# A change to a kernel

A Trainium2 kernel in raw Bass. Each change is traced through the code before it is run; then its result is given, and at the end why.

## The inputs

From the reference program:

~~~python
D_MODEL = 1024
BATCH = 1
SEQ = 256
DEPTH = 2
N_A_LAYERS = DEPTH // 2
N_B_LAYERS = DEPTH - N_A_LAYERS
DN_HEADS = 8
DN_HEAD_DIM = D_MODEL // DN_HEADS
DN_WIDTH = DN_HEADS * DN_HEAD_DIM
CONV_K = 4
DN_CHUNK = 64
DA_HEADS = 8
DA_HEAD_DIM = D_MODEL // (2 * DA_HEADS)
DA_V_DIM = 2 * DA_HEAD_DIM
DA_QK_WIDTH = 2 * DA_HEADS * DA_HEAD_DIM
DA_WIDTH = DA_HEADS * DA_V_DIM
Q_BLOCK = 128
N_GROUPS = 4
EXPERTS_PER_GROUP = 8
N_EXPERTS = N_GROUPS * EXPERTS_PER_GROUP
TOP_K = 2
EXPERT_FF = D_MODEL // 2
MOE_BLOCK = 128
ALPHA = (2 * DEPTH) ** 0.25
BETA_INIT = (8 * DEPTH) ** -0.25
LN_EPS = 1e-5
RMS_EPS = 1e-6
DEPTH_2 = 4
N_MIXERS = 3
ALPHA_2 = (2.0 * DEPTH_2) ** 0.25
BETA = (8.0 * DEPTH_2) ** -0.25
HEAD_NORM_EPS = 1e-6
HGRN_EXPAND = 128
HGRN_HEADS = D_MODEL // HGRN_EXPAND
HGRN_DK = HGRN_EXPAND
HGRN_DV = D_MODEL // HGRN_HEADS
HGRN_CHUNK = 64
MLSTM_HEADS = 8
MLSTM_DV = D_MODEL // MLSTM_HEADS
MLSTM_DQK = MLSTM_DV // 2
MLSTM_CONV = 4
MLSTM_CHUNK = 64
def setup_inputs(seed=0):
    out = dict(first_inputs(seed))
    for name, value in second_inputs(seed + 1).items():
        if name != "x":
            out[name + "_2"] = value
    return out
def setup_inputs(seed=0):
    import zlib
    import numpy as np
    out = dict(_drawn_inputs(seed))
    spreads = {}
    factors = {'a_norm_w': 6.704,
     'b_lambda': 6.588,
     'b_subln_w': 5.939,
     'hgrn_norm_w_2': 8.0,
     'hgrn_lb_logits_2': 5.995,
     'mlstm_norm_w_2': 22.124,
     's5_a_re_2': 64.0,
     's5_a_im_2': 64.0,
     's5_log_dt_2': 64.0,
     's5_b_re_2': 64.0,
     's5_b_im_2': 64.0,
     's5_c_re_2': 64.0,
     's5_c_im_2': 64.0}
    for name, (base, spread) in spreads.items():
        noise = np.random.default_rng([zlib.crc32(name.encode()), seed]).standard_normal(out[name].shape)
        drawn = base * np.exp(spread * noise) if base else spread * noise
        out[name] = __import__('jax').numpy.asarray(drawn.astype(out[name].dtype))
    for name, factor in factors.items():
        out[name] = (out[name] * factor).astype(out[name].dtype)
    return out
~~~

## The kernel

This version passes the check below. Parts that the changes do not touch are left out, as marked.

~~~python
import math
from contextlib import ExitStack
import numpy as np
import concourse.bass as bass
from concourse import mybir
F32 = mybir.dt.float32
F32R = mybir.dt.float32r
BF16 = mybir.dt.bfloat16
I16 = mybir.dt.int16
I32 = mybir.dt.int32
ALU = mybir.AluOpType
ACT = mybir.ActivationFunctionType
AX = mybir.AxisListType
P = 128
T = 256
TT = T // P
D = 1024
KT = D // P
# ... lines 19 to 33 left out
UNIT = KT * COLS
FT = COLS // P
GLU_LN = (5, 7, 9, 11)
# ... lines 37 to 56 left out
    def next(self):
        self.n += 1
        return self.n
def tiles_of(table, n, reader):
    return [(table, i, reader) for i in range(n)]
def build(nc, W, out):
    ctx = ExitStack()
    with ctx:
        jobs = Jobs()
        sems, counts = {}, {}
        def sem(name):
            if name not in sems:
                sems[name] = ctx.enter_context(nc.semaphore(name))
            return sems[name]
# ... lines 71 to 75 left out
        act_step, dve_step, pool_step = sem("act_step"), sem("dve_step"), sem("pool_step")
        act_steps, dve_steps, pool_steps = Count(), Count(), Count()
        act_took, dve_took, psum_ready = sem("act_took"), sem("dve_took"), sem("psum_ready")
# ... lines 79 to 100 left out
        hT, hT_r = (x.rearrange("p (j t) -> p j t", j=KT) for x in (hT_[:, 0, :], hT_r_[:, :]))
# ... lines 102 to 129 left out
        def scr(b, n=UNIT, at=0):
            flat = scratch[:, :, :].rearrange("p b n -> p (b n)")
            return flat[:, b * UNIT + at:b * UNIT + at + n]
        def scr_r(b, n=UNIT, at=0):
            return scratch_r[b][:, at:at + n]
# ... lines 135 to 166 left out
        def add_out(w, n, c0=0):
# ... lines 168 to 171 left out
            split_units(base, n, (2, 8))
# ... lines 173 to 175 left out
        def split_units(base, n, bufs, goes_on=False):
            for i in range(n):
                before = base + i - len(bufs) if goes_on or i >= len(bufs) else None
                split[base + i] = len(split), scr_r(bufs[i % len(bufs)]), before
        def unit_high(act, n):
            k, hi, before = split[n]
            await_unit(act, n)
            if before is not None:
                act.wait_ge(*used[before])
            act.copy(hi, slot(n)).then_inc(sem("unit_high"), 1)
        def unit_low(dve, n):
            k, hi, _ = split[n]
            dve.wait_ge(sem("unit_high"), k + 1)
            dve.tensor_tensor(slot_r(n), slot(n), hi, ALU.subtract).then_inc(sem("unit_split"), 1)
# ... lines 190 to 199 left out
        def project_channels(pe, stage, name, n, base, src):
            for i in range(n):
                pe.wait_ge(*bank_free(stage, name, i))
                bank = bank_of(stage, name, i).rearrange("p (c t) -> p c t", c=2)
                terms = products(pe, base + i, src)
                for c in range(2):
                    for j in range(KT):
                        for m, (w, x) in enumerate(terms):
                            mm = pe.matmul(bank[:, c, :], w[:, j, c * P:(c + 1) * P], x[:, j, :],
                                           start=(j == 0 and m == 0), stop=(j == KT - 1 and m == len(terms) - 1))
                mm.then_inc(psum_ready, 1)
        def project_tokens(pe, stage, name, which, base, src):
            for i in which:
                pe.wait_ge(*bank_free(stage, name, i))
                bank = bank_of(stage, name, i).rearrange("p (t c) -> p t c", t=TT)
                terms = products(pe, base + i, src)
                for t in range(TT):
                    for j in range(KT):
                        for m, (w, x) in enumerate(terms):
                            mm = pe.matmul(bank[:, t, :], x[:, j, t * P:(t + 1) * P], w[:, j, :],
                                           start=(j == 0 and m == 0), stop=(j == KT - 1 and m == len(terms) - 1))
                mm.then_inc(psum_ready, 1)
        def project_out(pe, base, n, src):
            for i in range(n):
                terms = products(pe, base + i, src)
                for t in range(TT):
                    for j in range(KT):
                        for m, (w, x) in enumerate(terms):
                            mm = pe.matmul(acc[:, t, i * COLS:(i + 1) * COLS], x[:, j, t * P:(t + 1) * P], w[:, j, :],
                                           start=(j == 0 and m == 0), stop=(j == KT - 1 and m == len(terms) - 1))
# ... lines 230 to 238 stand in the diff
            for t in range(TT):
                if n == 0 and t == 0:
                    pe.wait_ge(sem("x_landed"), 16)
                    pe.wait_ge(sem("masks_ready"), 1)
                for q in range(2):
                    if n > 0:
                        pe.wait_ge(sem("ln_done"), LN_PARTS * (n - 1) + 2 * t + q + 1)
                    pe.wait_ge(*bank_free(f"turn{n}", "hT", 2 * t + q))
                    bank = bank_of(f"turn{n}", "hT", 2 * t + q)
# ... lines 248 to 251 left out
        def turn_act(act, n):
            for t in range(TT):
                for q in range(2):
                    act.wait_ge(psum_ready, job(f"turn{n}", "hT", 2 * t + q))
                    bank = bank_of(f"turn{n}", "hT", 2 * t + q)
                    act.copy(hT[:, 4 * q:4 * q + 4, t * P:(t + 1) * P],
# ... lines 258 to 278 stand in the diff
        bn_s = small[:, 0:24].rearrange("p (t c s) -> p t c s", t=TT, c=2)
        mean_var = small[:, 24:28].rearrange("p (t s) -> p t s", t=TT)
        ln_sd = small[:, 28:30]
        ln_rstd = small[:, 30:32]
        def ln_params(pool, n, g, b):
            before, count = {0: ("head_normed", HEAD_NORM["dn"]), 2: ("head_normed", HEAD_NORM["da"]),
                             HG_LN[0]: ("head_normed", HEAD_NORM["hg0"]), ML_TURN: ("head_normed", HEAD_NORM["ml"]),
                             S5_TURN: ("s5_gelu", KT), HG_LN[1]: ("head_normed", HEAD_NORM["hg1"])}.get(n, ("ln_done", LN_PARTS * n))
# ... lines 287 to 289 left out
        def ln_dve(dve, n, alpha, wait_mix, mix=acc, by_tile=True):
# ... lines 291 to 306 left out
            for t in range(TT):
# ... lines 308 to 310 left out
                for x in halves:
                    v.scalar_tensor_tensor(out=h[:, t, x], in0=h[:, t, x], scalar=mean_var[:, t, 0:1], in1=ln_gb[:, 0, x],
                                           op0=ALU.subtract, op1=ALU.mult).then_inc(dve_step, 1)
# ... lines 314 to 323 left out
        glu_hi = {"gate": [scr_r(4), scr_r(0)], "up": [scr_r(5), scr_r(1)], "down": [scr_r(2), scr_r(3)]}
        silu_b = [scr(8, 512), scr(8, 512, 512)]
        hid_lo = [scr_r(8, 512), scr_r(8, 512, 512)]
        hid_hi = [scr_r(8, 512, 1024), scr_r(8, 512, 1536)]
# ... lines 328 to 399 left out
        def glu_high(act, g, kind, s, i=0):
# ... lines 401 to 405 left out
            act.copy(glu_hi[kind][s % 2], slot(n)).then_inc(sem(f"glu_{kind}_high"), 1)
        def glu_low(dve, g, kind, s, i=0):
# ... lines 408 to 410 left out
            dve.tensor_tensor(slot_r(n), slot(n), glu_hi[kind][s % 2], ALU.subtract).then_inc(sem(f"glu_{kind}_split"), 1)
# ... lines 412 to 422 left out
        def glu_dve_step(dve, g, s, i=0):
# ... lines 424 to 436 left out
            dve.tensor_tensor(lo, hid, hi, ALU.subtract).then_inc(sem("glu_hid_done"), 1)
# ... lines 438 to 462 left out
        def ffn_src(layer):
            w1, w2 = W["ffn_w_gate_up_2"], W["ffn_w_down_2"]
# ... lines 465 to 591 left out
        def head_norm_dve(dve, key, o, tmp, st, gate, w=None, eps=RMS_EPS, scale=1.0):
# ... lines 593 to 601 left out
            for t, hs in enumerate(halves):
# ... lines 603 to 613 left out
                else:
                    v.tensor_tensor(heads(x), heads(x), w.unsqueeze(1).broadcast_to([P, H, HD]), ALU.mult).then_inc(sem("head_normed"), 1)
# ... lines 616 to 625 left out
        def weigh_gate(pool, gate, w):
            pool.tensor_tensor(gate.rearrange("p (a n) -> p a n", n=HD), gate.rearrange("p (a n) -> p a n", n=HD),
                               w.unsqueeze(1).broadcast_to([P, 2 * H, HD]), ALU.mult).then_inc(sem("gate_weighted"), 1)
# ... lines 629 to 641 left out
        def o_turn_act(act, key):
            base, total = plan[f"{key}_out"]
            unit_high(act, base)
            for i in range(4):
                act.wait_ge(psum_ready, job(key, "oT", i))
                act.copy(oT_part(o_hi, i), bank_of(key, "oT", i).rearrange("p (c t) -> p c t", c=4)).then_inc(sem("o_high"), 1)
            for i in range(1, 4):
                unit_high(act, base + i)
        def o_turn_dve(dve, key):
            base, total = plan[f"{key}_out"]
            for i in range(4):
# ... lines 653 to 656 left out
                dve.tensor_tensor(oT_part(o_lo, i), bank_of(key, "oT", i).rearrange("p (c t) -> p c t", c=4),
                                  oT_part(o_hi, i), ALU.subtract).then_inc(dve_took, 1)
# ... lines 659 to 822 left out
        def dn_act(act):
            a = act
            for i in range(12):
# ... lines 826 to 832 left out
                a.copy(p[:, :, 3:3 + T], bank.rearrange("p (c n) -> p c n", c=2)).then_inc(act_took, 1)
# ... lines 834 to 871 left out
            for i in range(4):
                act.wait_ge(psum_ready, job("dn", "x0", i))
                bank = bank_of("dn", "x0", i)
                a.copy(X[:, 512 * i:512 * (i + 1)], bank).then_inc(act_took, 1)
                act.wait_ge(act_took, act_reads.next())
            for n in range(1, len(LEVELS)):
                for g in range(4):
# ... lines 879 to 882 left out
                    a.copy(T1[:, 512 * g:512 * (g + 1)], bank).then_inc(act_took, 1)
# ... lines 884 to 893 left out
            for name, dst in (("u0", u0), ("S", S_dn), ("u1", u1)):
                for i in range(2):
                    act.wait_ge(psum_ready, job("dn", name, i))
                    bank = bank_of("dn", name, i)
                    a.copy(dst[:, 512 * i:512 * (i + 1)], bank).then_inc(act_took, 1)
# ... lines 899 to 916 left out
        def dn_dve(dve):
# ... lines 918 to 976 left out
            v.tensor_tensor(kd, g_sum, gc[:, 0, :], ALU.subtract).then_inc(sem("dn_kd"), 1)
# ... lines 978 to 997 left out
            v.tensor_tensor(D16, D16, causal[:, :].unsqueeze(1).broadcast_to([P, 16, P]), ALU.mult).then_inc(dve_step, 1)
            dve.wait_ge(dve_step, dve_steps.next())
            B16 = m16(DB)
            v.tensor_tensor(B16, D16, strict[:, :].unsqueeze(1).broadcast_to([P, 16, P]), ALU.mult).then_inc(dve_step, 1)
# ... lines 1002 to 1008 left out
            for i in range(4):
# ... lines 1010 to 1023 left out
                v.tensor_tensor(x4, idb, x4, ALU.subtract).then_inc(sem("dn_xt"), 1)
                dve.wait_ge(sem("dn_xt"), done("dn_xt"))
            for n in range(1, len(LEVELS)):
# ... lines 1027 to 1032 left out
                for g in range(4):
                    x = slice(512 * g, 512 * (g + 1))
                    if n < len(LEVELS) - 1:
                        dve.wait_ge(psum_ready, job("dn", "u", 4 * n + g))
                        bank = bank_of("dn", "u", 4 * n + g)
                        v.tensor_tensor(X[:, x], X[:, x], bank, ALU.subtract).then_inc(dve_took, 1)
# ... lines 1039 to 1041 left out
                    v.tensor_tensor(XT[:, x], XT[:, x], bank, ALU.subtract).then_inc(dve_took, 1)
# ... lines 1043 to 1121 left out
        def route_dve(dve, l):
# ... lines 1123 to 1140 left out
            v.tensor_tensor(r_ge, grp, over(r_gmax, N_GROUPS), ALU.subtract).then_inc(sem("route_shift"), 1)
# ... lines 1142 to 1166 left out
            v.tensor_tensor(r_ex, r_m2, r_m1, ALU.subtract).then_inc(sem("route_shift"), 1)
# ... lines 1168 to 1252 left out
        def expert_src(layer, kind, half, e):
            w1, w2 = W["moe_w13"], W["moe_w2"]
# ... lines 1255 to 1381 left out
        def put_act(act, s, n):
            act.wait_ge(sem(f"{s}_turned"), n * 2 + 2)
            act.copy(put, psum[:, 0, 0:T]).then_inc(sem(f"{s}_put"), 1)
        def y0_act(act, s, n):
            act.wait_ge(sem(f"{s}_down_products"), n * 2 + 2)
            act.copy(moe_y[:, 0:512], psum[:, 2, :]).then_inc(sem(f"{s}_y0"), 1)
# ... lines 1388 to 1432 left out
        def spill_plan_dve(dve, l):
# ... lines 1434 to 1441 left out
            v.tensor_tensor(spill_cmp, count_up[:, 0:SPILL_BLOCKS].unsqueeze(2).broadcast_to([P, SPILL_BLOCKS, N_EXP]),
                            spill_end.unsqueeze(1).broadcast_to([P, SPILL_BLOCKS, N_EXP]), ALU.is_gt).then_inc(dve_step, 1)
# ... lines 1444 to 1450 left out
            v.tensor_tensor(n_spill, spill_end, n_spill, ALU.subtract).then_inc(dve_step, 1)
# ... lines 1452 to 1454 left out
            v.tensor_tensor(place, rank, n_spill.unsqueeze(1).broadcast_to([P, TT, N_EXP]), ALU.add).then_inc(dve_step, 1)
# ... lines 1456 to 1458 left out
            for k, chosen in enumerate((r_e1, r_e2)):
                v.tensor_tensor(r_cum[:, :, 0:N_EXP], chosen, place, ALU.mult).then_inc(dve_step, 1)
                dve.wait_ge(dve_step, dve_steps.next())
                v.tensor_reduce(place_k[:, k, :].unsqueeze(2), r_cum[:, :, 0:N_EXP], AX.X, ALU.add).then_inc(dve_step, 1)
                dve.wait_ge(dve_step, dve_steps.next())
            v.tensor_copy(gate_k[:, 0, :].unsqueeze(2), r_f).then_inc(dve_step, 1)
            dve.wait_ge(dve_step, dve_steps.next())
            v.tensor_tensor(gate_k[:, 1, :].unsqueeze(2), r_f, r_ex, ALU.mult).then_inc(dve_step, 1)
            dve.wait_ge(dve_step, dve_steps.next())
        def spill_pick_dve(dve, s, i):
            v = dve
            shape = [P, 2, TT, P]
            v.tensor_tensor(match, count_up.unsqueeze(1).unsqueeze(1).broadcast_to(shape),
                            place_k.unsqueeze(3).broadcast_to(shape), ALU.is_equal).then_inc(sem(f"{s}_matched"), 1)
# ... lines 1473 to 1475 left out
            v.tensor_tensor(match, match, gate_k.unsqueeze(3).broadcast_to(shape), ALU.mult).then_inc(sem(f"{s}_matched"), 1)
# ... lines 1477 to 1582 left out
        def da_act(act):
# ... lines 1584 to 1590 left out
            for n, (name, dst) in enumerate((("q", da_q), ("k", da_k))):
                for i in range(4):
                    act.wait_ge(psum_ready, job("da", name, i))
                    bank = bank_of("da", name, i)
                    a.copy(dst[:, 512 * i:512 * (i + 1)], bank).then_inc(act_took, 1)
# ... lines 1596 to 1605 left out
            def turned(hd):
                act.wait_ge(psum_ready, job("da", "aT", hd))
                bank = bank_of("da", "aT", hd)
                a.copy(da_aT[hd % 2], bank[:, 0:DA_S]).then_inc(act_took, 1)
# ... lines 1610 to 1628 left out
        def da_dve(dve):
# ... lines 1630 to 1642 left out
            v.tensor_tensor(da_lam[:, 4:5], da_lam[:, 3:4], da_lam[:, 2:3], ALU.subtract).then_inc(dve_step, 1)
# ... lines 1644 to 1646 left out
            for i in range(3, 11):
                unit_low(dve, plan["da_in"] + i)
# ... lines 1649 to 1660 left out
            def mix(hd):
# ... lines 1662 to 1670 left out
                for n, x in enumerate((slice(0, P), slice(P, DA_S))):
# ... lines 1672 to 1686 left out
            for hd in range(H):
                masked(2 * hd)
                masked(2 * hd + 1)
                if hd == 1:
                    unit_low(dve, plan["da_in"] + 11)
# ... lines 1692 to 1694 left out
                    out_of(hd - 2)
            mix(H - 1)
            out_of(H - 2)
# ... lines 1698 to 1704 stand in the diff
        hg_A10, hg_o, hg_tmp = scr(2, D), scr(5), scr(6)
        hg_lb, hg_om = (small[:, 80 + 16 * n:96 + 16 * n].rearrange("p (o h) -> p o h", o=2) for n in range(2))
        hg_e = small[:, 320:352].rearrange("p (l h) -> p l h", l=4)
# ... lines 1708 to 1710 left out
        def declare_hg(o):
# ... lines 1712 to 1717 left out
            t += tiles_of("o", 4, "dve")
            jobs.declare(f"hg{o}", t + declare_head_norm(), EIGHT)
# ... lines 1720 to 1734 stand in the diff
                for c in range(4):
                    m = 4 * g + c
# ... lines 1737 to 1776 left out
                        mm = e.matmul(dst, A16[:, 2 * hd + 1, :], v8[:, 1, hd, :], start=False, stop=True)
                mm.then_inc(psum_ready, 1)
# ... lines 1779 to 1784 stand in the diff
                act.wait_ge(sem("hg_lb_exp"), done("hg_lb_exp"))
            for i in range(4):
# ... lines 1787 to 1790 left out
                act.wait_ge(act_step, act_steps.next())
                a.activation(hg_k[:, x], bank, ACT.Sigmoid, scale=-1.0).then_inc(act_step, 1)
# ... lines 1793 to 1803 stand in the diff
            def projected(name, i):
                dst, f = {"g": (hg_g, ACT.Silu), "v": (hg_v, ACT.Copy)}[name]
# ... lines 1806 to 1819 left out
            for i in range(2):
                act.wait_ge(psum_ready, job(key, "x10", i))
                bank = bank_of(key, "x10", i)
                a.copy(hg_A10[:, 512 * i:512 * (i + 1)], bank).then_inc(act_took, 1)
# ... lines 1824 to 1826 left out
        def hg_pool(pool, o):
            g = pool
            for n in range(N_LV + 1):
                pool.wait_ge(sem("hg_exp"), (N_LV + 1) * o + n + 1)
                if n == 0:
                    pool.wait_ge(*taken(f"hg{o}", "q", 3))
# ... lines 1833 to 1835 left out
                pool.wait_ge(sem("hg_wq"), done("hg_wq"))
            pool.wait_ge(*taken(f"hg{o}", "g", 3))
# ... lines 1838 to 1843 stand in the diff
                dve.wait_ge(dve_step, dve_steps.next())
                v.tensor_tensor(hg_e, lb_log, hg_m.unsqueeze(1).broadcast_to([P, 4, H]), ALU.subtract).then_inc(sem("hg_lb_shift"), 1)
# ... lines 1846 to 1851 left out
                v.tensor_tensor(hg_e, hg_e, hg_s.unsqueeze(1).broadcast_to([P, 4, H]), ALU.mult).then_inc(dve_step, 1)
# ... lines 1853 to 1856 left out
                dve.wait_ge(dve_step, dve_steps.next())
                v.tensor_tensor(hg_lb[:, 1, :], hg_lb[:, 1, :], hg_e[:, 3, :], ALU.add).then_inc(dve_step, 1)
# ... lines 1859 to 1864 stand in the diff
                v.tensor_scalar(hg_lf[:, x], hg_lf[:, x], hg_om[:, o, hd:hd + 1], hg_lb[:, o, hd:hd + 1],
                                       ALU.mult, ALU.add).then_inc(dve_step, 1)
                dve.wait_ge(dve_step, dve_steps.next())
            v.tensor_scalar(hg_mask, hg_lf, HG_TINY, None, ALU.is_lt).then_inc(dve_step, 1)
# ... lines 1869 to 1874 stand in the diff
                if hd < H - 1:
                    last.then_inc(dve_step, 1)
# ... lines 1877 to 1882 stand in the diff
            v.memset(hg_mask, 1.0).then_inc(dve_step, 1)
            dve.wait_ge(dve_step, dve_steps.next())
# ... lines 1885 to 1888 left out
            def exponents(n):
# ... lines 1890 to 1892 left out
                W = hg_W[n % 2]
                if n < N_LV:
                    nb = UNIT // (2 * m)
                    w, b = (x.rearrange("p (b f r) -> p b f r", f=2, r=m) for x in (W, hg_b))
                    ref = b[:, :, 0, m - 1:m].broadcast_to([P, nb, m])
                    if m < 64:
                        v.tensor_tensor(w[:, :, 1, :], b[:, :, 1, :], ref, ALU.subtract).then_inc(dve_step, 1)
# ... lines 1900 to 1903 left out
                    v.tensor_tensor(w[:, :, 0, :], ref, b[:, :, 0, :], ALU.subtract).then_inc(sem("hg_shift"), 1)
# ... lines 1905 to 1907 left out
                end = lambda c: b[:, :, c, 63:64].broadcast_to([P, H, 64])
# ... lines 1909 to 1912 left out
                v.tensor_tensor(w[:, :, 1, :], end(1), b[:, :, 1, :], ALU.subtract).then_inc(dve_step, 1)
                dve.wait_ge(dve_step, dve_steps.next())
                v.tensor_tensor(w[:, :, 0, :], end(0), b[:, :, 0, :], ALU.subtract).then_inc(dve_step, 1)
# ... lines 1916 to 1918 left out
            def k_part(n):
                m = 1 << n
                dve.wait_ge(sem("hg_exp"), (N_LV + 1) * o + n + 1)
                w, k = (x.rearrange("p (b f r) -> p b f r", f=2, r=m)[:, :, 0, :] for x in (hg_W[n % 2], hg_k))
# ... lines 1923 to 1926 left out
            for g in range(4):
                dve.wait_ge(psum_ready, job(key, "d", g))
                bank = bank_of(key, "d", g)
                v.tensor_tensor(A16[:, 4 * g:4 * g + 4, :], bank.rearrange("p (c n) -> p c n", c=4),
                                          ident[:, :].unsqueeze(1).broadcast_to([P, 4, P]), ALU.mult).then_inc(dve_took, 1)
                dve.wait_ge(dve_took, dve_reads.next())
            for n in range(N_LV):
                exponents(n + 1)
                k_part(n)
                pick = level[:, n, :].bitcast(I16).unsqueeze(1).broadcast_to([P, 4, P])
# ... lines 1937 to 1967 left out
        def ml_pe(pe, base):
            e = pe
            wait_turned(pe, ML_TURN)
# ... lines 1971 to 2026 left out
        def ml_act(act):
            a = act
            base = plan["ml_in"]
            a.copy(ml_gate_r[0], ml_gate_w[:, :, :]).then_inc(sem("ml_gate_high"), 1)
# ... lines 2031 to 2081 left out
        def ml_pool(pool):
            g = pool
            pool.wait_ge(sem("ln_done"), LN_PARTS * ML_TURN)
# ... lines 2085 to 2092 left out
            g.tensor_tensor(g3, g3, ml_w.unsqueeze(1).broadcast_to([P, TT, D]), ALU.mult).then_inc(sem("ml_gate"), 1)
            pool.wait_ge(sem("ml_gate"), done("ml_gate"))
        def ml_dve(dve):
# ... lines 2096 to 2105 left out
            v.tensor_tensor(ml_gate_r[1], ml_gate_w[:, :, :], ml_gate_r[0], ALU.subtract).then_inc(sem("ml_gate_low"), 1)
# ... lines 2107 to 2120 left out
            v.tensor_tensor(r_f, r_f, r_x, ALU.subtract).then_inc(dve_step, 1)
            dve.wait_ge(dve_step, dve_steps.next())
            v.tensor_tensor_scan(r_b, ones[0:H, 0:1].broadcast_to([H, T]), r_f, 0.0, ALU.mult, ALU.add).then_inc(dve_step, 1)
            dve.wait_ge(dve_step, dve_steps.next())
            v.tensor_tensor(r_i, r_i, r_b, ALU.subtract).then_inc(dve_step, 1)
# ... lines 2126 to 2152 left out
            for i in range(4):
                dve.wait_ge(psum_ready, job("ml", "M", i))
                bank = bank_of("ml", "M", i)
                for c in range(2):
                    hd = 2 * i + c
                    v.tensor_scalar(ml_D[:, hd, 0:T], bank[:, c * T:(c + 1) * T], ml_aT[:, 0, hd:hd + 1], 0.0,
                                           ALU.subtract, ALU.max).then_inc(dve_step, 1)
                    dve.wait_ge(dve_step, dve_steps.next())
                    last = v.tensor_scalar(ml_D[:, hd, T:ML_S], bank[:, c * T + P:(c + 1) * T], ml_aT[:, 1, hd:hd + 1],
                                           0.0, ALU.subtract, ALU.max)
# ... lines 2163 to 2167 left out
            for i in range(10, 12):
                unit_low(dve, base + i)
            dve.wait_ge(sem("ml_D_exp"), 1)
            diag = ml_D.rearrange("p h (a n) -> p h a n", a=3)
            for n in (0, 2):
                v.tensor_tensor(diag[:, :, n, :], diag[:, :, n, :],
                                       causal[:, :].unsqueeze(1).broadcast_to([P, H, P]), ALU.mult).then_inc(dve_step, 1)
# ... lines 2175 to 2200 left out
        QT = 4
# ... lines 2202 to 2204 left out
        s5_u, s5_BT, s5_CT, s5_y = scr(0), m16(scr(1)), m16(scr(2)), scr(3)
# ... lines 2206 to 2208 left out
        s5_cst = scr(5).rearrange("p (r q n) -> p r q n", r=2, n=P)
        s5_t = scr(7, 2 * S5_TILES * S5_C).rearrange("p (r j c) -> p r j c", r=2, c=S5_C)
# ... lines 2211 to 2217 stand in the diff
        s5 = {k: small[:, 288 + 32 * i:320 + 32 * i] for i, k in enumerate(names)}
        s5_parity = small[:, 700:702]
        s5_pow = sb("s5_pow", [P, 2, 8, S5_TILES])
        s5_ldt = small[:, 704:704 + S5_G]
        s5_pt = [scr(9, 1024).rearrange("p (r a t) -> p r a t", r=2, a=QT),
                 hT[:, 0:4, :].rearrange("p (r a) (b t) -> p r (a b) t", r=2, b=2)]
# ... lines 2224 to 2226 left out
        s5_base = [scr(9, 1024, 1024).rearrange("p (r a t) -> p r a t", r=2, a=S5_TILES),
                   hT[:, 4:8, :].rearrange("p (r a) (b t) -> p r (a b) t", r=2, t=S5_BASE)]
        def declare_s5():
            t = tiles_of("u", 4, "act") + tiles_of("bT", 4, "act") + tiles_of("cT", 4, "act")
            for q in range(KT):
                t += [("bu", QT * q + j, "dve") for j in range(QT)]
# ... lines 2233 to 2236 left out
        def s5_pe(pe, base):
            e = pe
            wait_turned(pe, S5_TURN)
            project_channels(pe, "s5", "u", 4, base, hT_parts(S5_TURN))
# ... lines 2241 to 2253 left out
            pe.wait_ge(*taken("s5", "cT", 3))
            def y_of(q):
# ... lines 2256 to 2267 stand in the diff
                    pe.wait_ge(*bank_free("s5", "bu", QT * q + j))
                    bank = bank_of("s5", "bu", QT * q + j)
                    rows_ = slice(32 * j, 32 * j + 32)
                    for r in range(2):
                        mm = e.matmul(bank[:, r * T:(r + 1) * T], s5_BT[rows_, r * KT + q, :], u8[rows_, q, :],
# ... lines 2273 to 2278 left out
        def s5_act(act):
            a = act
            for i in range(2):
                unit_high(act, plan["s5_in"] + i)
# ... lines 2283 to 2292 left out
            for i in range(4):
                act.wait_ge(psum_ready, job("s5", "u", i))
                bank = bank_of("s5", "u", i)
                a.copy(s5_u[:, 512 * i:512 * (i + 1)], bank).then_inc(act_took, 1)
                act.wait_ge(act_took, act_reads.next())
                if i < 2:
                    unit_high(act, plan["s5_in"] + 2 + i)
            for name, dst in (("bT", s5_BT), ("cT", s5_CT)):
                for i in range(4):
                    act.wait_ge(psum_ready, job("s5", name, i))
                    bank = bank_of("s5", name, i)
                    a.copy(dst[:, 4 * i:4 * i + 4, :], bank.rearrange("p (c n) -> p c n", c=4)).then_inc(act_took, 1)
                    act.wait_ge(act_took, act_reads.next())
            for q in range(KT):
# ... lines 2307 to 2310 left out
                a.copy(s5_oT[0][:, q, :], x).then_inc(sem("s5_high"), 1)
            base = plan["s5_out"][0]
            for i in range(6):
                unit_high(act, base + i)
            for i in range(4):
                if i < 2:
                    unit_high(act, base + 6 + i)
# ... lines 2318 to 2324 left out
        def s5_pool(pool):
            g = pool
            pool.wait_ge(sem("ln_done"), LN_PARTS * (S5_TURN - 1))
            g.dma_start(s5_ldt[:, :], W["s5_log_dt_2"][0].partition_broadcast(P)).then_inc(sem("s5_landed"), 16)
            for r, (b, c) in enumerate((("s5_b_re_2", "s5_c_re_2"), ("s5_b_im_2", "s5_c_im_2"))):
# ... lines 2330 to 2334 left out
            def double(tab, x, k, tiles):
# ... lines 2336 to 2348 left out
                g.tensor_tensor(c1, c1, x0, ALU.subtract).then_inc(pool_step, 1)
# ... lines 2350 to 2358 left out
            for q in range(KT):
# ... lines 2360 to 2363 left out
                if q >= 2:
                    pool.wait_ge(sem("s5_x"), q - 1)
                tab, tiles = s5_tab[q % 2], slice(QT * q, QT * (q + 1))
                for r in range(2):
                    g.tensor_copy(tab[:, r, :, 0:S5_BASE], s5_base[min(q, 1)][:, r, tiles, :]).then_inc(pool_step, 1)
# ... lines 2369 to 2376 left out
        def s5_dve(dve):
# ... lines 2378 to 2398 left out
            v.tensor_scalar(n_, n_, MAGIC, None, ALU.subtract).then_inc(dve_step, 1)
# ... lines 2400 to 2417 left out
            for k in range(7):
# ... lines 2419 to 2424 left out
                v.tensor_tensor(c2, c2, n_, ALU.subtract).then_inc(dve_step, 1)
# ... lines 2426 to 2434 left out
            for i in range(2, 4):
                unit_low(dve, plan["s5_in"] + i)
# ... lines 2437 to 2451 left out
            for dst, x, y, op in ((cr, nr, ni, ALU.add), (ci, ni, nr, ALU.subtract)):
# ... lines 2453 to 2462 left out
            for b in range(2):
                ps = slice(64 * b, 64 * b + 64)
                sh = [64, S5_TILES, S5_C]
                for r, (x, y, op) in enumerate(((cr, ci, ALU.subtract), (ci, cr, ALU.add))):
# ... lines 2467 to 2492 left out
            def low_of(q):
                x = slice(T * q, T * (q + 1))
# ... lines 2495 to 2501 stand in the diff
                for j in range(QT):
                    dve.wait_ge(psum_ready, job("s5", "bu", QT * q + j))
                    bank = bank_of("s5", "bu", QT * q + j)
                    re, im = (bank[:, r * T:(r + 1) * T].unsqueeze(1).broadcast_to([P, 2, T]) for r in range(2))
                    v.tensor_tensor(w[:, :, j, :], re, tab[:, :, j, :], ALU.mult).then_inc(dve_step, 1)
                    dve.wait_ge(dve_step, dve_steps.next())
                    v.tensor_tensor(g[:, :, j, :], im, tab[:, :, j, :], ALU.mult).then_inc(dve_took, 1)
# ... lines 2509 to 2511 left out
                v.tensor_tensor(w[:, 1, :, :], g[:, 0, :, :], w[:, 1, :, :], ALU.subtract).then_inc(dve_step, 1)
                dve.wait_ge(dve_step, dve_steps.next())
                for j in range(QT):
                    mag = s5["mag"][:, QT * q + j:QT * q + j + 1].broadcast_to([P, T])
# ... lines 2516 to 2530 stand in the diff
                if q >= 2:
                    low_of(q - 2)
# ... lines 2533 to 2535 left out
            for i in range(8):
                unit_low(dve, plan["s5_out"][0] + i)
        def s5_mix_dve(dve, t, c):
            x = slice(512 * c, 512 * (c + 1))
            dve.wait_ge(sem(OUT_UNIT), plan["s5_out"][1])
# ... lines 2541 to 2544 left out
        plan = {}
        def plan_out(stage, w, n=4):
            plan[stage] = add_out(w, n)
# ... lines 2548 to 2550 left out
        plan["dn_in"] = add_projection("dn", "qkv", first_w, 0, 12)
# ... lines 2552 to 2559 left out
        plan["da_in"] = add_projection("da", "q", W["b_w_q"][0], 0, 4)
        add_projection("da", "k", W["kv_w"], 0, 4)
        add_projection("da", "v", W["kv_w"], D, 4)
        split_units(plan["da_in"], 12, (4, 8, 9))
# ... lines 2564 to 2568 left out
        def plan_hg(o):
            declare_turn(HG_LN[o])
            declare_hg(o)
# ... lines 2572 to 2577 stand in the diff
        def plan_ffn(n, turn):
            declare_turn(turn)
            ffn[n] = Glu(FF // COLS, ffn_src(n))
        plan_hg(0)
        plan_ffn(0, 5)
        declare_turn(ML_TURN)
        declare_ml()
        w = W["mlstm_w_in_2"][0]
        plan["ml_in"] = add_projection("ml", "qk", w, 0, 4)
        add_projection("ml", "og", w, 2 * D, 4)
        add_projection("ml", "v", w, D, 4)
        split_units(plan["ml_in"], 12, (8, 9))
        plan_out("ml_out", W["mlstm_w_out_2"][0])
        plan_ffn(1, 7)
        declare_turn(S5_TURN)
        declare_s5()
        plan["s5_in"] = add_projection("s5", "u", W["s5_w_in_2"][0], 0, 4)
        split_units(plan["s5_in"], 4, (1, 2))
        plan_out("s5_out", W["s5_w_out_2"][0])
        plan["s5_zb"] = add_projection("s5", "zb", W["s5_w_out_2"][0], D, 4)
        split_units(plan["s5_zb"], 4, (2, 8), goes_on=True)
# ... lines 2599 to 2601 left out
        def wait_out(stage):
            return lambda dve, t, c: dve.wait_ge(sem(OUT_UNIT), plan[stage][1] - 2 + 2 * c)
# ... lines 2604 to 2613 left out
        def _(pool):
# ... lines 2615 to 2618 left out
            for n, (g, b) in enumerate(norms):
                if n == HG_LN[0]:
                    hg_pool(pool, 0)
                if n == ML_TURN:
                    ml_pool(pool)
                if n == S5_TURN:
                    s5_pool(pool)
                if n == HG_LN[1]:
# ... lines 2627 to 2631 left out
        def _(pe):
            def out_of(key):
                for i in range(4):
                    pe.wait_ge(*taken(key, "oT", i))
                project_out(pe, plan[f"{key}_out"][0], 4, (o_hi, o_lo))
# ... lines 2637 to 2662 left out
            turn_pe(pe, S5_TURN)
            s5_pe(pe, plan["s5_in"])
            pe.wait_ge(sem("s5_split"), KT)
            project_out(pe, plan["s5_out"][0], 4, s5_oT)
            project_tokens(pe, "s5", "zb", range(4), plan["s5_zb"], s5_oT)
            turn_pe(pe, 9)
            swiglu(9, ffn[2])
            turn_pe(pe, HG_LN[1])
            hg_pe(pe, 1, plan["hg1_in"])
# ... lines 2672 to 2675 left out
        def _(act):
            def norm(n):
                ln_act(act, n)
                if n + 1 < N_LN:
                    (turn_parts_act if n + 1 in TURN_LO else turn_act)(act, n + 1)
# ... lines 2681 to 2711 left out
        def _(dve):
# ... lines 2713 to 2717 left out
            turn_parts_dve(dve, 2)
            da_dve(dve)
            ln_dve(dve, 2, ALPHA_FIRST, wait_out("da_out"), by_tile=False)
# ... lines 2721 to 2726 stand in the diff
            turn_parts_dve(dve, 5)
            glu_dve(dve, ffn[0])
            ln_dve(dve, 5, ALPHA_SECOND, wait_glu(ffn[0]))
            turn_parts_dve(dve, ML_TURN)
# ... lines 2731 to 2733 left out
            turn_parts_dve(dve, 7)
            glu_dve(dve, ffn[1])
            ln_dve(dve, 7, ALPHA_SECOND, wait_glu(ffn[1]))
            turn_parts_dve(dve, S5_TURN)
            s5_dve(dve)
            glu_ahead_dve(dve, ffn[2])
            ln_dve(dve, 8, ALPHA_SECOND, s5_mix_dve, s5_mix, by_tile=False)
# ... lines 2741 to 2746 stand in the diff
            turn_parts_dve(dve, 11)
            glu_dve(dve, ffn[3])
# ... lines 2749 to 2762 left out
~~~

## The check

Each version is built for the chip and then run in the instruction-level simulator with its race detector on. The run must end, and the outputs must be finite and agree with the reference within bounds. A version can fail by a data race, a semaphore race, a deadlock, NaN or inf, wrong values, a read of memory that it has not written, or a refusal by the build. The simulator fills memory that was never written with NaN and refuses most reads of bytes that still belong to an earlier tile. The race detector takes semaphore waits and drains, with what follows from them, as order. Queue order serves between TensorE's matmuls and transposes, except in the row-tile case below; on another engine it does not order a compute instruction's write after an earlier compute instruction's read, whatever the distance. It also counts as data races, when nothing orders them, two engines on one PSUM bank and 32-partition quadrant, reads included; two matmuls from different row tiles of one tiling mode into one bank and quadrant; and two Pool instructions in which different Q7 cores both read or both write the same 16 partitions, the cores being counted from each operand's start partition. A wait on an engine's compute instruction covers its earlier compute instructions. Most reads of SBUF or PSUM bytes last written under another tensor's name are refused, padding included.

## Change 1, to the kernel above

~~~diff
--- before.py
+++ after.py
@@ -230,9 +230,11 @@
                 mm.then_inc(sem(OUT_UNIT), 1)
         N_LN, LN_PARTS = 12, 2 * TT
         ML_TURN, S5_TURN = 6, 8
-        TURN_LO = {2: 7, ML_TURN: 6, S5_TURN: 8, **{n: 7 for n in GLU_LN}}
+        HG_LN = (4, 10)
+        TURN_LO = {2: 7, ML_TURN: 6, S5_TURN: 8, **{n: 7 for n in GLU_LN + HG_LN}}
         def hT_parts(n):
-            return hT_r, scr_r(TURN_LO[n]).rearrange("p (j t) -> p j t", j=KT)
+            high, low = (scr_r(b).rearrange("p (j t) -> p j t", j=KT) for b in (6, TURN_LO[n]))
+            return (high if n in HG_LN else hT_r), low
         def declare_turn(n):
             jobs.declare(f"turn{n}", tiles_of("hT", 4, "dve" if n in TURN_LO else "act"), FOUR)
         def turn_pe(pe, n):
@@ -258,21 +260,22 @@
                                          bank.rearrange("p (c t) -> p c t", c=4)).then_inc(act_took, 1)
                     act.wait_ge(act_took, act_reads.next())
         def turn_parts_act(act, n):
+            hT_hi = hT_parts(n)[0]
             for i in range(4):
                 t, q = i // 2, i % 2
                 act.wait_ge(psum_ready, job(f"turn{n}", "hT", i))
-                act.copy(hT_r[:, 4 * q:4 * q + 4, t * P:(t + 1) * P],
+                act.copy(hT_hi[:, 4 * q:4 * q + 4, t * P:(t + 1) * P],
                          bank_of(f"turn{n}", "hT", i).rearrange("p (c t) -> p c t", c=4)).then_inc(sem("turn_high"), 1)
                 act.wait_ge(sem("turn_high"), done("turn_high"))
         def turn_parts_dve(dve, n):
-            hT_lo = hT_parts(n)[1]
+            hT_hi, hT_lo = hT_parts(n)
             for i in range(4):
                 t, q = i // 2, i % 2
                 dve.wait_ge(sem("turn_high"), done("turn_high_read"))
                 dve.wait_ge(psum_ready, job(f"turn{n}", "hT", i))
                 dve.tensor_tensor(hT_lo[:, 4 * q:4 * q + 4, t * P:(t + 1) * P],
                                   bank_of(f"turn{n}", "hT", i).rearrange("p (c t) -> p c t", c=4),
-                                  hT_r[:, 4 * q:4 * q + 4, t * P:(t + 1) * P], ALU.subtract).then_inc(dve_took, 1)
+                                  hT_hi[:, 4 * q:4 * q + 4, t * P:(t + 1) * P], ALU.subtract).then_inc(dve_took, 1)
                 dve.wait_ge(dve_took, dve_reads.next())
         def wait_turned(pe, n):
             pe.wait_ge(*taken(f"turn{n}", "hT", 3))
@@ -1698,7 +1701,6 @@
             out_of(H - 1)
             head_norm_dve(dve, "da", da_o, da_tmp, st_h, None, da_norm_w[:, :], scale=1.0 - LAM_INIT)
             o_turn_dve(dve, "da")
-        HG_LN = (4, 10)
         HG_TINY = 2.0 ** -60
         hg_q, hg_k, hg_lf, hg_v, hg_g, hg_b = (scr(n) for n in range(6))
         hg_W, hg_AT, hg_mask = [scr(6), scr(8)], scr(7), scr(9)
@@ -1720,15 +1722,15 @@
         def hg_pe(pe, o, base):
             e, key = pe, f"hg{o}"
             wait_turned(pe, HG_LN[o])
-            project_channels(pe, key, "f", 4, base, hT)
-            project_channels(pe, key, "q", 4, base + 4, hT)
+            project_channels(pe, key, "f", 4, base, hT_parts(HG_LN[o]))
+            project_channels(pe, key, "q", 4, base + 4, hT_parts(HG_LN[o]))
             def project(name, i):
                 project_tokens(pe, key, name, (i,), base + {"g": 8, "v": 12}[name], hT)
+            pe.wait_ge(sem("hg_k"), o + 1)
             for unit in HG_AHEAD:
                 project(*unit)
             q16, k16, A16 = m16(hg_q), m16(hg_k), m16(hg_AT)
             pe.wait_ge(*taken(key, "q", 3))
-            pe.wait_ge(sem("hg_k"), o + 1)
             for g in range(4):
                 pe.wait_ge(*bank_free(key, "d", g))
                 bank = bank_of(key, "d", g)
@@ -1779,6 +1781,9 @@
             o_turn_pe(pe, key, hg_o)
         def hg_act(act, o):
             a, key = act, f"hg{o}"
+            base = plan[f"hg{o}_in"]
+            for i in range(2):
+                unit_high(act, base + i)
             if o == 0:
                 act.wait_ge(sem("hg_lb_shift"), 1)
                 a.activation(hg_e, hg_e, ACT.Exp).then_inc(sem("hg_lb_exp"), 1)
@@ -1793,11 +1798,14 @@
                 act.wait_ge(act_step, act_steps.next())
                 a.copy(hg_b[:, x], bank).then_inc(act_took, 1)
                 act.wait_ge(act_took, act_reads.next())
+                unit_high(act, base + i + 2)
             for i in range(4):
                 act.wait_ge(psum_ready, job(key, "q", i))
                 bank = bank_of(key, "q", i)
                 a.activation(hg_q[:, 512 * i:512 * (i + 1)], bank, ACT.Silu).then_inc(act_took, 1)
                 act.wait_ge(act_took, act_reads.next())
+                if i < 2:
+                    unit_high(act, base + i + 6)
             act.wait_ge(sem("hg_arg"), o + 1)
             a.activation(hg_lf, hg_lf, ACT.Ln).then_inc(sem("hg_log"), 1)
             act.wait_ge(sem("hg_log"), done("hg_log"))
@@ -1838,6 +1846,9 @@
             weigh_gate(pool, hg_g, hg_norm_w[:, o, :])
         def hg_dve(dve, o):
             v, key = dve, f"hg{o}"
+            base = plan[f"hg{o}_in"]
+            for i in range(2):
+                unit_low(dve, base + i)
             if o == 0:
                 lt = lb_log.rearrange("p l h -> p h l")
                 v.tensor_reduce(hg_m, lt, AX.X, ALU.max).then_inc(dve_step, 1)
@@ -1859,6 +1870,10 @@
                 dve.wait_ge(dve_step, dve_steps.next())
                 v.tensor_scalar(hg_om, hg_lb, -1.0, 1.0, ALU.mult, ALU.add).then_inc(dve_step, 1)
                 dve.wait_ge(dve_step, dve_steps.next())
+            v.tensor_tensor(hT[:, :, :], *hT_parts(HG_LN[o]), ALU.add).then_inc(dve_step, 1)
+            dve.wait_ge(dve_step, dve_steps.next())
+            for i in range(2, 6):
+                unit_low(dve, base + i)
             dve.wait_ge(*taken(key, "f", 3))
             for hd in range(H):
                 x = slice(T * hd, T * (hd + 1))
@@ -1869,6 +1884,7 @@
             dve.wait_ge(dve_step, dve_steps.next())
             v.tensor_scalar(hg_lf, hg_lf, HG_TINY, None, ALU.max).then_inc(sem("hg_arg"), 1)
             dve.wait_ge(sem("hg_arg"), done("hg_arg"))
+            unit_low(dve, base + 6)
             for hd in range(H):
                 x = slice(T * hd, T * (hd + 1))
                 last = v.tensor_scalar(hg_k[:, x], hg_k[:, x], hg_om[:, o, hd:hd + 1], None, ALU.mult)
@@ -1877,6 +1893,7 @@
                     dve.wait_ge(dve_step, dve_steps.next())
             last.then_inc(sem("hg_k"), 1)
             dve.wait_ge(sem("hg_k"), done("hg_k"))
+            unit_low(dve, base + 7)
             dve.wait_ge(sem("hg_log"), o + 1)
             v.copy_predicated(hg_lf, hg_mask.bitcast(I32), hg_b).then_inc(dve_step, 1)
             dve.wait_ge(dve_step, dve_steps.next())
@@ -2211,7 +2228,7 @@
         def quad(x):
             return x.rearrange("p (r a t) -> p r a t", r=2, a=QT)
         s5_tab = [quad(scr(4)), quad(scr(5))]
-        s5_w, s5_g, s5_x = quad(scr(6)), quad(scr(7)), [quad(scr(8)), quad(scr(9))]
+        s5_w, s5_g = [quad(scr(6)), quad(scr(8))], [quad(scr(7)), quad(scr(9))]
         s5_oT = [x.rearrange("p (j t) -> p j t", j=KT) for x in (scr_r(0), scr_r(3))]
         s5_sg, s5_mix = (scr(n).rearrange("p (t d) -> p t d", t=TT) for n in (1, 6))
         names = ("dt", "mag", "th", "n", "r", "sin", "half", "den", "cr", "ci", "tmp", "nr")
@@ -2256,12 +2273,13 @@
                 pe.wait_ge(sem("s5_x"), q + 1)
                 pe.wait_ge(*bank_free("s5", "y", q))
                 bank = bank_of("s5", "y", q)
-                x = s5_x[q % 2]
+                w, g = s5_w[q % 2], s5_g[q % 2]
                 for j in range(QT):
                     rows_ = slice(32 * j, 32 * j + 32)
-                    for r in range(2):
-                        mm = e.matmul(bank[rows_, 0:T], s5_CT[:, r * KT + q, rows_], x[:, r, j, :],
-                                      start=(r == 0), stop=(r == 1))
+                    terms = ((0, w[:, 0, j, :]), (0, g[:, 1, j, :]), (1, w[:, 1, j, :]), (1, g[:, 0, j, :]))
+                    for n, (r, x) in enumerate(terms):
+                        mm = e.matmul(bank[rows_, 0:T], s5_CT[:, r * KT + q, rows_], x,
+                                      start=(n == 0), stop=(n == len(terms) - 1))
                 mm.then_inc(psum_ready, 1)
             for q in range(KT):
                 for j in range(QT):
@@ -2495,7 +2513,7 @@
                 dve.wait_ge(sem("s5_high"), q + 1)
                 v.tensor_tensor(s5_oT[1][:, q, :], s5_y[:, x], s5_oT[0][:, q, :], ALU.subtract).then_inc(sem("s5_split"), 1)
             for q in range(KT):
-                tab, w, g, x = s5_tab[q % 2], s5_w, s5_g, s5_x[q % 2]
+                tab, w, g = s5_tab[q % 2], s5_w[q % 2], s5_g[q % 2]
                 dve.wait_ge(sem("s5_table"), q + 1)
                 if q >= 2:
                     dve.wait_ge(psum_ready, job("s5", "y", q - 2))
@@ -2516,15 +2534,13 @@
                     for r in range(2):
                         v.tensor_tensor_scan(g[:, r, j, :], mag, w[:, r, j, :], 0.0, ALU.mult, ALU.add).then_inc(dve_step, 1)
                         dve.wait_ge(dve_step, dve_steps.next())
-                tab2, w2, g2, x2 = (y.rearrange("p r a t -> p r (a t)") for y in (tab, w, g, x))
-                g_re, g_im = (g2[:, r, :].unsqueeze(1).broadcast_to([P, 2, QT * T]) for r in range(2))
-                v.tensor_tensor(x2, g_re, tab2, ALU.mult).then_inc(dve_step, 1)
-                dve.wait_ge(dve_step, dve_steps.next())
-                v.tensor_tensor(w2, g_im, tab2, ALU.mult).then_inc(dve_step, 1)
-                dve.wait_ge(dve_step, dve_steps.next())
-                v.tensor_tensor(x2[:, 0, :], x2[:, 0, :], w2[:, 1, :], ALU.subtract).then_inc(dve_step, 1)
-                dve.wait_ge(dve_step, dve_steps.next())
-                v.tensor_tensor(x2[:, 1, :], x2[:, 1, :], w2[:, 0, :], ALU.add).then_inc(sem("s5_x"), 1)
+                tab2, w2, g2 = (y.rearrange("p r a t -> p r (a t)") for y in (tab, w, g))
+                v.tensor_tensor(w2, g2[:, 0, :].unsqueeze(1).broadcast_to([P, 2, QT * T]), tab2, ALU.mult).then_inc(dve_step, 1)
+                dve.wait_ge(dve_step, dve_steps.next())
+                v.tensor_tensor(g2[:, 0, :], g2[:, 1, :], tab2[:, 0, :], ALU.mult).then_inc(dve_step, 1)
+                dve.wait_ge(dve_step, dve_steps.next())
+                v.scalar_tensor_tensor(out=g2[:, 1, :], in0=g2[:, 1, :], scalar=-1.0, in1=tab2[:, 1, :],
+                                       op0=ALU.mult, op1=ALU.mult).then_inc(sem("s5_x"), 1)
                 dve.wait_ge(sem("s5_x"), done("s5_x"))
                 if q >= 1:
                     y_of(q - 1)
@@ -2572,6 +2588,7 @@
             w = W["hgrn_w_in_2"][o]
             plan[f"hg{o}_in"] = add_projection(f"hg{o}", "f", w, D, 4)
             add_projection(f"hg{o}", "q", w, 0, 4)
+            split_units(plan[f"hg{o}_in"], 8, (8, 3))
             add_projection(f"hg{o}", "g", w, 3 * D, 4)
             add_projection(f"hg{o}", "v", w, 2 * D, 4)
             plan_out(f"hg{o}_out", W["hgrn_w_out_2"][o])
@@ -2721,6 +2738,7 @@
             route_dve(dve, 1)
             experts_dve(dve, moe[1])
             ln_dve(dve, 3, ALPHA_FIRST, wait_experts(moe[1]))
+            turn_parts_dve(dve, HG_LN[0])
             hg_dve(dve, 0)
             glu_ahead_dve(dve, ffn[0])
             ln_dve(dve, 4, ALPHA_SECOND, wait_out("hg0_out"), by_tile=False)
@@ -2741,6 +2759,7 @@
             turn_parts_dve(dve, 9)
             glu_dve(dve, ffn[2])
             ln_dve(dve, 9, ALPHA_SECOND, wait_glu(ffn[2]))
+            turn_parts_dve(dve, HG_LN[1])
             hg_dve(dve, 1)
             glu_ahead_dve(dve, ffn[3])
             ln_dve(dve, 10, ALPHA_SECOND, wait_out("hg1_out"), by_tile=False)
~~~

### Trace

1. Hunks in order.
- `HG_LN` moves up. Turns 4 and 10 join `TURN_LO`, low half in scratch 7, high half in scratch 6 instead of `hT_r`.
- `turn_parts_act` and `turn_parts_dve` take the high view from `hT_parts`.
- `hg_pe`: f and q use the split parts; the `hg_k` wait moves ahead of the `HG_AHEAD` projections.
- `hg_act`: eight `unit_high` calls.
- `hg_dve`: eight `unit_low` calls and an add that rebuilds `hT`.
- S5: `s5_w` is scratch 6/8, `s5_g` is 7/9, `s5_x` is gone. PE accumulates four terms instead of two. The DVE tail has three instructions instead of four.
- `split_units(..., 8, (8, 3))` in the plan; two DVE calls of `turn_parts_dve`.

2. Turn bookkeeping. `declare_turn` now names "dve" as reader for 4 and 10, and the ACT `norm` picks `turn_parts_act` through `TURN_LO`. DVE calls `turn_parts_dve` after ln 3 and after ln 9, where ACT turns n+1. Each call adds four `turn_high` and four `turn_high_read`, so the two running counts keep step across 2, 4, 5, ... Bank i is read by ACT, then by DVE after `turn_high`; ACT is then on another of four banks. No mismatch appears.

3. Is scratch 6 or 7 still in use when turn 4 or 10 writes it? ACT writes after `psum_ready` of the turn, which PE reaches behind all its earlier matmuls and behind `ln_done`. That covers PE reads and earlier DVE work. For turn 10 the preceding GLU keeps its low half in 7, read by PE earlier in the same queue. The MoE buffers before turn 4 are largely left out; the printed chain through ln 3 orders the work that feeds it.

4. Split indices. `split[base + i] = len(split)` numbers by plan order: dn_out, da_in, da_out, hg0 units 0..7, hg0_out, ml_in, and so on; hg1 comes after `s5_zb`. ACT and DVE issue 0..7 before `o_turn_*`, in that order, so `unit_high >= k + 1` matches. The q projection is added directly after f, so base+4..7 are the q units.

5. Buffers of the split: even units in scratch 8, odd in 3.
- First trip: units 0 and 1 have `before` None, so ACT writes 8 and 3 with no wait of their own. ACT has passed the turn's `psum_ready`, so GLU 9's `hid` reads on PE are done and DVE's are behind `ln_done`.
- Middle: `unit_high(base + 2)` after f0 waits for unit 0 used.
- Last: after q1, unit 7 waits for unit 5 used, which q1 is.

6. Could the three engines lock? ACT gives highs 0,1; DVE gives lows 0,1 before the lower-bound work, so PE runs f0 and f1. ACT for o=0 waits `hg_lb_shift`, which DVE issues after lows 0,1, already supplied. ACT's f loop gives highs 2..5; DVE gives lows 2..5 and then waits for f3. DVE sends `hg_arg`, then waits for high 6, which follows q0 (unit 4, low already given). `hg_k` follows, then low 7, whose high follows q1. PE needs low 6 for q2 and low 7 for q3, and only afterwards meets `pe.wait_ge(sem("hg_k"), o + 1)`. ACT's Ln waits `hg_arg`, already sent. No cycle.

7. Does the moved wait cover the rebuilt `hT`? DVE issues `v.tensor_tensor(hT[:, :, :], *hT_parts(HG_LN[o]), ALU.add)` before the `hg_k` increment and waits it on `dve_step`. PE reads `hT` for g and v only after `hg_k`. In the other direction, the add overwrites bytes that PE read in the preceding stage; DVE had waited for this turn's `psum_ready`, issued after those matmuls. The Trainium skill's TensorE page says matmuls complete in program order, so that is enough.

8. When do scratch 6, 7, 8 and 3 change owner inside hg? `hg_W[0]` is 6, `hg_AT` 7, `hg_W[1]` 8, `hg_v` 3. DVE waits `hg_log >= o + 1` before the mask copy, and exponents are defined after it. ACT's Ln comes after ACT took q3, so every f and q matmul has finished reading 6, 7, 8 and 3. `hg_v` is written after a v projection, behind q3 on PE; q3 itself had waited for low 7, so DVE's read of scratch 3 is over too. The exponents call for n=0 is left out, but its definition sits below that wait.

9. S5 arithmetic. After the scans g holds (re, im) and tab is (t0, t1). Old result: re·t0 − im·t1 and re·t1 + im·t0. New: `w2` = (re·t0, re·t1); then g0 = im·t0, with g0's old value already consumed and waited; then g1 = (im·−1)·t1. PE terms: C0 with w0 and g1, giving re·t0 − im·t1; C1 with w1 and g0, giving re·t1 + im·t0. They agree. `start` falls on the first of four and `stop` on the last, per 32-partition quadrant, so each j has its own zero region as the PSUM page describes it.

10. S5 buffer turnover. At q=0 DVE uses 6/7, at q=1 8/9, at q=2 6/7 again after `dve.wait_ge(psum_ready, job("s5", "y", q - 2))`, that is y0, which stands before the j loop. At q=7, 8/9 wait for y5. PE's `s5_x >= q + 1` covers all earlier DVE writes of w and g. Pool's reuse of tab waits `s5_x >= q - 1`; the last tab read now carries that increment.

11. Scratch 9 holds `s5_base[0]` and `s5_pt[0]`. DVE now writes `s5_g[1]` there during q=1's bu loop, earlier than `s5_x[1]` was written, yet after `s5_table >= 2`. Pool's q=0 copy from `s5_base[0]` is before that; from q=1 the printed index is `min(q, 1)`, in `hT`. The choice of `s5_pt` inside the Pool loop is left out and cannot be checked.

12. Scratch 8 now serves q=7 too, and `s5_out` units use (2, 8). ACT reaches those `unit_high` calls after its q=7 copy, which depends on y7 read by DVE, so PE has left 8. `s5_mix` in 6 is written by DVE after the output units. Closed.

13. Operands: the hi/lo inputs of the add are float32r SBUF views, as in `unit_low`, with an fp32 output; the `scalar_tensor_tensor` is all SBUF at partition 0, one quadrant. Legal on VectorE.

14. Weighing: no fault was found. The riskiest new access is PE's read of the DVE-built `hT` in g and v, closed by the moved `hg_k` wait. The remaining doubt is in unprinted lines around `s5_pt` and the MoE scratch. The forecast is a pass.

Verdict before the run: it passes the check (chance of passing: 80 in 100).

### Result

The version passed the check.

## Why change 1 passed

A near version read memory that it had not written, or went out of bounds:

~~~text
RuntimeError: Attempt to read data for sbuf tensor scratch_r7 (id: 29) accessed memory that's potentially conflicting with
  - scratch (line 96, 
~~~

From that version to this one:

~~~diff
--- before.py
+++ after.py
@@ -2739,4 +2739,5 @@
             experts_dve(dve, moe[1])
             ln_dve(dve, 3, ALPHA_FIRST, wait_experts(moe[1]))
+            turn_parts_dve(dve, HG_LN[0])
             hg_dve(dve, 0)
             glu_ahead_dve(dve, ffn[0])
@@ -2759,4 +2760,5 @@
             glu_dve(dve, ffn[2])
             ln_dve(dve, 9, ALPHA_SECOND, wait_glu(ffn[2]))
+            turn_parts_dve(dve, HG_LN[1])
             hg_dve(dve, 1)
             glu_ahead_dve(dve, ffn[3])
~~~

The easiest place to break was the low half of the transposed input. `hT_parts(n)` now gives turns 4 and 10 `scr_r(6)` and `scr_r(TURN_LO[n])`, which is `scr_r(7)`. ACT fills only the high half in `turn_parts_act`; the low half is written by `dve.tensor_tensor(hT_lo[...], ..., ALU.subtract)` inside `turn_parts_dve`. The two added calls, `turn_parts_dve(dve, HG_LN[0])` and `turn_parts_dve(dve, HG_LN[1])`, are what run that write before `hg_dve`.

The near version lacks exactly those two lines. Its message refuses a read of `scratch_r7` because the memory conflicts with `scratch`: the bytes of block 7 were last written under the other name. The rule is the check's own: most reads of bytes last written under another tensor's name are refused. The message does not name the reading instruction. Likely it is the DVE add that rebuilds `hT` from `hT_parts(HG_LN[o])`: the f projection on PE stands behind `wait_turned`, which counts the DVE takes that the missing calls would have made.

With the calls present, `dve_took` from the low write also satisfies `wait_turned`, since `declare_turn` names "dve" as reader. The rebuilt `hT` then reaches PE for g and v behind `pe.wait_ge(sem("hg_k"), o + 1)`, which now stands before the `HG_AHEAD` projections.

On a chip. No chip run of this version is shown, and a pass in the simulator leaves that open.

The trace in hindsight. The forecast was right. Step 2 holds the decisive fact: DVE calls `turn_parts_dve` after ln 3 and after ln 9. It used the calls to balance `turn_high` and `turn_high_read`, and did not say that they alone write the low half of turns 4 and 10 under the name by which it is read, so the risk shown by the near version was closed only in passing. Steps 3, 8 and 11 leaned on left-out lines (the MoE scratch, the first `exponents` call, the choice of `s5_pt`); the pass settles these for the simulator only.

To carry over. When a change moves operands into a scratch block with two tensor names, check that each half is written under the name it is read by, by a call actually present on the writing engine's queue for every new turn.
